# Reordering of the first projection unit: weight prefetch in half-blocks, a third early raw weight block, earlier bias table load, and a new product order

A Trainium2 kernel in Tile, reviewed for correctness before it was run.

## The reference

~~~python
import math
import jax, jax.numpy as jnp
from jax import lax
import numpy as np
D_MODEL = 1024
BATCH = 1
SEQ = 2048
DEPTH = 1
HEAD_DIM = 64
HEADS_PER_GROUP = 8
ATTN_GROUPS = ((128, 1), (512, 4), (2048, 16))
N_GROUPS = len(ATTN_GROUPS)
N_ATTN_HEADS = N_GROUPS * HEADS_PER_GROUP
ATTN_WIDTH = HEADS_PER_GROUP * HEAD_DIM
QKV_WIDTH = N_GROUPS * 3 * ATTN_WIDTH
BLOCK = 128
POOL_WINDOWS = (2, 4, 8, 16)
POOL_GROUPS = len(POOL_WINDOWS)
POOL_WIDTH = D_MODEL // 2
PGW = POOL_WIDTH // POOL_GROUPS
NUM_BUCKETS = 32
MAX_DISTANCE = 2048
EPS = 1e-6
SPLIT_SIZES = (QKV_WIDTH, ATTN_WIDTH, POOL_WIDTH, POOL_WIDTH, D_MODEL, D_MODEL)
SPLIT_POINTS = (QKV_WIDTH,
                QKV_WIDTH + ATTN_WIDTH,
                QKV_WIDTH + ATTN_WIDTH + POOL_WIDTH,
                QKV_WIDTH + ATTN_WIDTH + 2 * POOL_WIDTH,
                QKV_WIDTH + ATTN_WIDTH + 2 * POOL_WIDTH + D_MODEL)
IN_WIDTH = QKV_WIDTH + ATTN_WIDTH + 2 * POOL_WIDTH + 2 * D_MODEL
kernel_name = "hybrid_dilated_attn_pool_gated_block"
def rmsnorm(x, g):
    xf = x.astype(jnp.float32)
    y = xf * lax.rsqrt(jnp.mean(xf * xf, axis=-1, keepdims=True) + EPS)
    return (y * g.astype(jnp.float32)).astype(x.dtype)
def t5_bucket(n):
    max_exact = NUM_BUCKETS // 2
    nf = jnp.maximum(n, 1).astype(jnp.float32)
    large = max_exact + (jnp.log(nf / max_exact) / math.log(MAX_DISTANCE / max_exact)
                         * (NUM_BUCKETS - max_exact)).astype(jnp.int32)
    large = jnp.minimum(large, NUM_BUCKETS - 1)
    return jnp.where(n < max_exact, n, large)
def to_sub(t, dil):
    B, S = t.shape[:2]
    L = S // dil
    t = t.reshape((B, L, dil) + t.shape[2:])
    t = jnp.moveaxis(t, 2, 1)
    return t.reshape((B * dil, L) + t.shape[3:])
def from_sub(t, B, dil):
    L = t.shape[1]
    t = t.reshape((B, dil, L) + t.shape[2:])
    t = jnp.moveaxis(t, 1, 2)
    return t.reshape((B, L * dil) + t.shape[3:])
def dilated_window_attention(q, k, v, dil, n_back, bias_g):
    B, S, H, Dh = q.shape
    L = S // dil
    nb = -(-L // BLOCK)
    pad = nb * BLOCK - L
    Bd = B * dil
    def sub(t):
        return jnp.pad(to_sub(t, dil), ((0, 0), (0, pad), (0, 0), (0, 0)))
    def band(t):
        tp = jnp.pad(t, ((0, 0), (BLOCK, 0), (0, 0), (0, 0)))
        prev = tp[:, :-BLOCK].reshape(Bd, nb, BLOCK, H, Dh)
        cur = t.reshape(Bd, nb, BLOCK, H, Dh)
        return jnp.concatenate([prev, cur], axis=2)
    qb = sub(q).reshape(Bd, nb, BLOCK, H, Dh)
    kb = band(sub(k))
    vb = band(sub(v))
    i = jnp.arange(BLOCK)[:, None]
    j = jnp.arange(2 * BLOCK)[None, :]
    dist = BLOCK + i - j
    band_ok = (dist >= 0) & (dist <= n_back)
    key_ok = (jnp.arange(nb)[:, None, None] * BLOCK - BLOCK + j[None]) >= 0
    mask = band_ok[None] & key_ok
    bucket = t5_bucket(jnp.clip(dist, 0, n_back) * dil)
    bias = jnp.transpose(bias_g[bucket].astype(jnp.float32), (2, 0, 1))
    logits = jnp.einsum('znqhd,znkhd->znhqk', qb, kb).astype(jnp.float32) * (HEAD_DIM ** -0.5)
    logits = jnp.where(mask[None, :, None], logits + bias[None, None], -jnp.inf)
    m = jnp.max(logits, axis=-1, keepdims=True)
    p = jnp.exp(logits - m)
    denom = jnp.sum(p, axis=-1)
    o = jnp.einsum('znhqk,znkhd->znqhd', p.astype(vb.dtype), vb).astype(jnp.float32)
    o = o / jnp.moveaxis(denom, 2, 3)[..., None]
    lse = jnp.moveaxis(m[..., 0] + jnp.log(denom), 2, 3)
    o = o.reshape(Bd, nb * BLOCK, H, Dh)[:, :L]
    lse = lse.reshape(Bd, nb * BLOCK, H)[:, :L]
    return from_sub(o, B, dil), from_sub(lse, B, dil)
def multiscale_pool(u):
    B, S, C = u.shape
    uf = u.astype(jnp.float32)
    csp = jnp.pad(jnp.cumsum(uf, axis=1), ((0, 0), (1, 0), (0, 0)))
    t = jnp.arange(S)
    outs = []
    for g, win in enumerate(POOL_WINDOWS):
        cg = csp[:, :, g * PGW:(g + 1) * PGW]
        lo = jnp.maximum(t + 1 - win, 0)
        s = cg[:, 1:] - cg[:, lo]
        cnt = jnp.minimum(t + 1, win).astype(jnp.float32)
        outs.append(s / cnt[None, :, None])
    return jnp.concatenate(outs, axis=-1) - uf
def setup_inputs(seed: int = 0) -> dict:
    key = jax.random.key(seed)
    ks = jax.random.split(key, 14)
    f32 = jnp.float32
    nrm = lambda k, shape, s: (jax.random.normal(k, shape, f32) * s).astype(f32)
    return {
        "x": nrm(ks[0], (BATCH, SEQ, D_MODEL), 1.0),
        "c": nrm(ks[1], (BATCH, D_MODEL), 1.0),
        "norm_g": 1.0 + nrm(ks[2], (DEPTH, D_MODEL), 0.05),
        "w_ada": nrm(ks[3], (DEPTH, D_MODEL, 3 * D_MODEL), 0.5 * D_MODEL ** -0.5),
        "b_ada": nrm(ks[4], (DEPTH, 3 * D_MODEL), 0.01),
        "w_in": nrm(ks[5], (DEPTH, D_MODEL, IN_WIDTH), D_MODEL ** -0.5),
        "pool_w": nrm(ks[6], (DEPTH, POOL_GROUPS, PGW, PGW), PGW ** -0.5),
        "pool_scale": 1.0 + nrm(ks[7], (DEPTH, POOL_WIDTH), 0.1),
        "w_attn_br": nrm(ks[8], (DEPTH, ATTN_WIDTH, D_MODEL), ATTN_WIDTH ** -0.5),
        "w_pool_br": nrm(ks[9], (DEPTH, POOL_WIDTH, D_MODEL), POOL_WIDTH ** -0.5),
        "w_out": nrm(ks[10], (DEPTH, D_MODEL, D_MODEL), D_MODEL ** -0.5),
        "rel_bias": nrm(ks[11], (NUM_BUCKETS, N_ATTN_HEADS), 0.5),
        "final_g": 1.0 + nrm(ks[12], (D_MODEL,), 0.05),
    }
def reference(x, c, norm_g, w_ada, b_ada, w_in, pool_w, pool_scale, w_attn_br, w_pool_br, w_out, rel_bias, final_g):
    B, S, D = x.shape
    for l in range(DEPTH):
        mod = c @ w_ada[l] + b_ada[l]
        shift, scale, gate = jnp.split(mod, 3, axis=-1)
        h = rmsnorm(x, norm_g[l]) * (1.0 + scale[:, None]) + shift[:, None]
        proj = h @ w_in[l]
        qkv, z_attn, u_pool, z_pool, g_attn, g_pool = jnp.split(proj, SPLIT_POINTS, axis=-1)
        qkv = qkv.reshape(B, S, N_GROUPS, 3, HEADS_PER_GROUP, HEAD_DIM)
        outs, lses = [], []
        for gi, (win, dil) in enumerate(ATTN_GROUPS):
            bias_g = rel_bias[:, gi * HEADS_PER_GROUP:(gi + 1) * HEADS_PER_GROUP]
            o, lse = dilated_window_attention(qkv[:, :, gi, 0], qkv[:, :, gi, 1], qkv[:, :, gi, 2],
                                              dil, win // dil, bias_g)
            outs.append(o)
            lses.append(lse)
        wts = jax.nn.softmax(jnp.stack(lses, axis=0), axis=0)
        attn = jnp.sum(wts[..., None] * jnp.stack(outs, axis=0), axis=0)
        attn = attn.reshape(B, S, ATTN_WIDTH).astype(x.dtype)
        y_attn = (attn * jax.nn.silu(z_attn)) @ w_attn_br[l]
        pooled = multiscale_pool(u_pool).reshape(B, S, POOL_GROUPS, PGW)
        mixed = jnp.einsum('bsgc,gce->bsge', pooled, pool_w[l].astype(jnp.float32))
        mixed = (mixed.reshape(B, S, POOL_WIDTH) * pool_scale[l]).astype(x.dtype)
        y_pool = (mixed * jax.nn.silu(z_pool)) @ w_pool_br[l]
        merged = jax.nn.sigmoid(g_attn) * y_attn + jax.nn.sigmoid(g_pool) * y_pool
        x = x + gate[:, None] * (merged @ w_out[l])
    return rmsnorm(x, final_g)
_drawn_inputs = setup_inputs
def setup_inputs(seed=0):
    import zlib
    import numpy as np
    out = dict(_drawn_inputs(seed))
    spreads = {}
    factors = {'norm_g': 3.259, 'b_ada': 8.0}
    for name, (base, spread) in spreads.items():
        noise = np.random.default_rng([zlib.crc32(name.encode()), seed]).standard_normal(out[name].shape)
        drawn = base * np.exp(spread * noise) if base else spread * noise
        out[name] = __import__('jax').numpy.asarray(drawn.astype(out[name].dtype))
    for name, factor in factors.items():
        out[name] = (out[name] * factor).astype(out[name].dtype)
    return out
~~~

## The kernel before

This version passed the check below.

Parts that the change does not touch are left out, as marked.

~~~python
from contextlib import ExitStack
from itertools import chain, islice
import numpy as np
import concourse.bass as bass
import concourse.tile as tile
from concourse import mybir
from concourse.masks import make_identity
from concourse._compat import with_exitstack
F32 = mybir.dt.float32
F32R = mybir.dt.float32r
AF = mybir.ActivationFunctionType
ALU = mybir.AluOpType
AX = mybir.AxisListType
PSUM = bass.MemoryType.PSUM
DRAM = bass.MemoryType.DRAM
P = 128
S = 2048
D = 1024
HALF = 1024
KC = D // P
NH = 8
EPS = 1e-6
NEG = -1e30
OFF_Z, OFF_U, OFF_ZP, OFF_GA, OFF_GP = 4608, 5120, 5632, 6144, 7168
WINS = (2, 4, 8, 16)
STEP = (1, 4, 8)
NHIST = (1, 4, 8)
GORDER = (1, 2, 0)
PAD = 16
FW = 383
RW = 132
NBIG = 34
def buckets():
    n = np.arange(S + 1)
    nf = np.maximum(n, 1).astype(np.float32)
    large = 16 + (np.log(nf / np.float32(16)) / np.float32(np.log(S / 16)) * np.float32(16)).astype(np.int32)
    return np.where(n < 16, n, np.minimum(large, 31))
def bucket_table():
    bucket = buckets()
    tab = np.zeros((33, 3, FW), np.float32)
    for g in range(3):
        for s in range(FW):
# ... lines 43 to 45 left out
            else:
                tab[32, g, s] = NEG
    return tab
def prev_masks():
    k, q = np.arange(P)[:, None], np.arange(P)[None]
    return np.concatenate([k > q, (k + q) % 2 == 1], axis=1).astype(np.float32)
def stream():
    seq = []
    for hp in range(4):
        for g in GORDER:
            b = g * 1536 + hp * P
            seq += [("in", b + 512, "col"), ("in", b, "col"), ("in", b + 1024, "col")]
    seq += [("in", OFF_U + c * P, "col") for c in range(4)]
    seq += [("in", OFF_ZP + c * P, "col") for c in range(4)]
    for off, br in ((OFF_GP, "pbr"), (OFF_GA, "abr")):
        if br == "abr":
            seq += [("in", OFF_Z + c * P, "col") for c in range(4)]
        for u in range(4):
            seq += [("in", off + u * 256, "col"), (br, u * 256, "wide0"), ("in", off + u * 256 + P, "col")]
    seq += [("out", n * 256, k) for n in range(4) for k in ("wide0", "wide1")]
    return seq
def pack_weights(w):
    res = []
    for src, c0, kind in stream():
        a = w[src].reshape(-1, P, w[src].shape[1])
        if kind == "col":
            a = a[:, :, c0:c0 + P]
        else:
            k0 = 4 * int(kind[-1])
            a = a[k0:k0 + 4, :, c0:c0 + 256]
        res.append(a.transpose(1, 0, 2).reshape(P, 1024))
    return np.stack(res)
def tview(ap, g, t):
    if g == 0:
        return ap[:, t * P:(t + 1) * P]
    if g == 1:
        n, r = divmod(t, 4)
        return ap[:, 512 * n + r:512 * (n + 1):4]
    return ap[:, t::8]
def by_tile(ap, g):
    return ap if g == 0 else ap.rearrange("p (i r) -> p r i", r=STEP[g])
def kslot(g, t):
    if g == 1:
        n, r = divmod(t, 4)
        return r * 256 + n * P
    return t * P
def run(*gens):
    for g in gens:
        for _ in g:
            pass
def weave(main, n_main, side, n_side, skip=0):
    done = 0
    for i, _ in enumerate(main):
        while i >= skip and done < (i + 1 - skip) * n_side // (n_main - skip):
            done += 1
            next(side, None)
def mixed(main, side):
    for _ in main:
        next(side, None)
        yield
@with_exitstack
def block_kernel(ctx: ExitStack, tc: tile.TileContext, x, cols, b_gate, w_ada, wpk, pool_w, rel_bias, final_g, onehot,
                 cntw, prevs, out):
    nc = tc.nc
    const = ctx.enter_context(tc.tile_pool(name="const", bufs=1))
    big = ctx.enter_context(tc.tile_pool(name="big", bufs=NBIG))
    wp = ctx.enter_context(tc.tile_pool(name="wp", bufs=1))
    att = ctx.enter_context(tc.tile_pool(name="att", bufs=2))
    sm = ctx.enter_context(tc.tile_pool(name="sm", bufs=4))
    dram = ctx.enter_context(tc.tile_pool(name="dram", bufs=1, space=DRAM))
    ps_mm = ctx.enter_context(tc.tile_pool(name="ps_mm", bufs=2, space=PSUM))
    ps_qk = ctx.enter_context(tc.tile_pool(name="ps_qk", bufs=2, space=PSUM))
    ps_t = ctx.enter_context(tc.tile_pool(name="ps_t", bufs=1, space=PSUM))
    ps_o = ctx.enter_context(tc.tile_pool(name="ps_o", bufs=1, space=PSUM))
    et = mybir.EngineType
    start = ExitStack()
    start.enter_context(tc.manual_schedule(engines={et.PE, et.SP, et.DVE, et.Activation, et.Pool}))
    cnt = [0]
    pending_stores = []
    freed = []
    def store(dst, src, wait=4):
        pending_stores.append([wait, dst, src])
    def tick(n=1):
        for p in pending_stores:
            p[0] -= n
        freed[:] = [i - 1 for i in freed]
        while freed and freed[0] <= 0:
            freed.pop(0)
            fetch_part()
        while pending_stores and pending_stores[0][0] <= 0:
            _, dst, src = pending_stores.pop(0)
            nc.sync.dma_start(out=dst, in_=src)
    def b4(dtype=F32, name="b", n=HALF):
        cnt[0] += 1
        return big.tile([P, n], dtype, name=f"{name}{cnt[0]}", tag="b")
    def mm():
        return ps_mm.tile([P, HALF], F32, name="mm", tag="mm")
    def tp():
        return ps_t.tile([P, 512], F32, name="tp", tag="tp")
    seq = stream()
    n_blocks = len(seq)
    first_out = n_blocks - 8
    order = (list(range(n_blocks)) + list(range(first_out, n_blocks))) * 2
    raws, parts, state = {}, {}, {"raw": 0, "part": 0, "used": 0}
    def fetch_raw():
        i = state["raw"]
        if i < len(order):
            t = wp.tile([P, HALF], F32, name="wraw", tag="wraw", bufs=2)
            nc.sync.dma_start(out=t, in_=wpk[order[i]])
            raws[i] = t
            state["raw"] += 1
    def fetch_part(copy=nc.vector.tensor_copy):
        i = state["part"]
        if i >= 2 * len(order):
            return
        b, q = divmod(i, 2)
        raw = raws[b][:, q * 512:(q + 1) * 512]
        hi = wp.tile([P, 512], F32R, name="whi", tag="whi", bufs=6)
        lo = wp.tile([P, 512], F32R, name="wlo", tag="wlo", bufs=6)
        copy(out=hi, in_=raw)
        nc.gpsimd.tensor_tensor(out=lo, in0=raw, in1=hi.bitcast(F32), op=ALU.subtract)
        parts[i] = (hi, lo)
        state["part"] += 1
        if q == 1:
            del raws[b]
            fetch_raw()
    def take(kind):
        b = state["used"]
        state["used"] += 1
        assert seq[order[b]][2] == kind, (seq[order[b]], kind)
        n = P if kind == "col" else 256
        res = []
        for q in range(2):
            hi, lo = parts.pop(2 * b + q)
            res += [(hi[:, i:i + n], lo[:, i:i + n]) for i in range(0, 512, n)]
        return res
    def free():
        freed.append(2)
    def split(dst_hi, dst_lo, src, eng=nc.gpsimd):
        nc.scalar.copy(out=dst_hi, in_=src)
        eng.tensor_tensor(out=dst_lo, in0=src, in1=dst_hi.bitcast(F32), op=ALU.subtract)
    def mm3(ps, wparts, mparts, csl=slice(0, P), frees=True):
        nk = len(wparts)
        for k in range(nk):
            whi, wlo = wparts[k][0][:, csl], wparts[k][1][:, csl]
            mhi, mlo = mparts[k]
            for j, (w, m) in enumerate(((whi, mhi), (whi, mlo), (wlo, mhi))):
                for n in range(2):
                    nc.tensor.matmul(ps[:, n * 512:(n + 1) * 512], lhsT=w, rhs=m[:, n * 512:(n + 1) * 512],
                                     start=(k == 0 and j == 0), stop=(k == nk - 1 and j == 2))
            if frees and k in (nk // 2 - 1, nk - 1):
                free()
            tick()
            yield
    ident = const.tile([P, P], F32, name="ident")
    make_identity(nc, ident)
    ones = const.tile([P, P], F32, name="ones")
    nc.vector.memset(ones, 1.0)
    col = const.tile([P, 36], F32, name="col")
    nc.sync.dma_start(out=col, in_=cols)
    c_col, ng_col, bsh_col, bsc_col, psc_col = (col[:, a:b] for a, b in ((0, 8), (8, 16), (16, 24), (24, 32), (32, 36)))
    cw = const.tile([P, 4, 16], F32, name="cw")
    prevm = const.tile([P, 2, P], mybir.dt.bfloat16, name="prevm")
    mhalf = const.tile([P, 1], F32, name="mhalf")
    nc.vector.memset(mhalf, -0.5)
    def load_x(h, p, dst):
        nc.sync.dma_start(out=dst, in_=x[h * HALF + p * P:h * HALF + (p + 1) * P, :])
    def rstd(ssq, eng=nc.vector):
        ms = sm.tile([P, 1], F32, name="ms")
        eng.tensor_scalar(out=ms, in0=ssq, scalar1=1.0 / D, scalar2=EPS, op0=ALU.mult, op1=ALU.add)
        r = sm.tile([P, 1], F32, name="r")
        nc.gpsimd.tensor_tensor(out=r, in0=ms, in1=mhalf, op=ALU.pow)
        return r
    def new_x(h, p):
        xt = b4(name="x")
        load_x(h, p, xt)
        return xt
    def x_norm(xt):
        junk = att.tile([P, D], mybir.dt.bfloat16, name="junk", tag="l", bufs=3)
        ssq = sm.tile([P, 1], F32, name="ssq")
        nc.scalar.activation(out=junk, in_=xt, func=AF.Square, accum_out=ssq)
        r = rstd(ssq, nc.gpsimd)
        nc.vector.tensor_scalar(out=xt, in0=xt, scalar1=r, scalar2=None, op0=ALU.mult)
        return xt
    btab = dram.tile([3, NH, P, 256], F32, name="btab")
    fd = dram.tile([3, NH, FW], F32, name="fd")
    rb = const.tile([33, 24], F32, name="rb")
    nc.vector.memset(rb, 1.0)
    nc.sync.dma_start(out=rb[0:32, :], in_=rel_bias)
    oh = b4(name="oh")
    oh2 = b4(name="oh")
    nc.sync.dma_start(out=oh[0:33, :2 * FW], in_=onehot[:, :2 * FW])
    nc.sync.dma_start(out=oh2[0:33, :FW], in_=onehot[:, 2 * FW:])
    def offset_rows():
        for g in range(3):
            src = oh2[0:33, :FW] if g == 2 else oh[0:33, g * FW:(g + 1) * FW]
            ps = bank(g)
            nc.tensor.matmul(ps[0:NH, :FW], lhsT=rb[:, g * NH:(g + 1) * NH], rhs=src, start=True, stop=True)
            f = b4(name="fs")[:NH, :FW]
            nc.scalar.copy(out=f, in_=ps[0:NH, :FW])
            nc.sync.dma_start(out=fd[g], in_=f)
    def bias_tables():
        for g in GORDER:
            src = bass.AP(tensor=fd.tensor, offset=fd.offset + g * NH * FW + 127, ap=[[FW, NH], [-1, P], [1, 256]])
            nc.sync.dma_start(out=btab[g], in_=src)
    wav = w_ada.rearrange("(k p) n -> p k n", p=P)
    def bank(i):
        if i % 4 < 2:
            return ps_qk.tile([P, 512], F32, name="hp", tag="qk")
        return tp() if i % 4 == 2 else ps_o.tile([P, 512], F32, name="ops", tag="ops")
    def transposed_x(tiles, p0, hp_):
        n = len(tiles) * P
        for k in range(KC):
            ps = bank(k)
            for j, xt in enumerate(tiles):
                nc.tensor.transpose(ps[:, j * P:(j + 1) * P], xt[:, k * P:(k + 1) * P], ident)
            if len(hp_) == k:
                hp_.append((b4(F32R, "hhi"), b4(F32R, "hlo")))
            hi, lo = (t[:, p0 * P:p0 * P + n] for t in hp_[k])
            t = att.tile([P, 512], F32, name="hraw", tag="l", bufs=3)[:, :n]
            nc.scalar.activation(out=t, in_=ps[:, :n], func=AF.Identity, scale=gmul[:, k:k + 1],
                                 bias=shift_c[:, k:k + 1])
            nc.vector.tensor_copy(out=hi, in_=t)
            (nc.gpsimd if k % 2 else nc.vector).tensor_tensor(out=lo, in0=t, in1=hi.bitcast(F32), op=ALU.subtract)
            yield
    xT = [b4(name="xT") for _ in range(KC)]
    def raw_x(q, k):
        ps = bank(k)
        for j in range(4):
            nc.tensor.transpose(ps[:, j * P:(j + 1) * P], xs[4 * q + j][:, k * P:(k + 1) * P], ident)
        nc.scalar.copy(out=xT[k][:, q * 512:(q + 1) * 512], in_=ps)
    shift_c = const.tile([P, KC], F32, name="shift_c")
    scale_c = const.tile([P, KC], F32, name="scale_c")
    gmul = const.tile([P, KC], F32, name="gmul")
    hparts = []
    xs = [new_x(0, p) for p in range(8)]
    def ada_load(b):
        ts = []
        for q in range(4):
            t = b4(name="wada")
            for j in range(2):
                nc.sync.dma_start(out=t.rearrange("p (k j n) -> p k j n", j=2, n=256)[:, :, j, :],
                                  in_=wav[:, 2 * q:2 * q + 2, j * D + b * 256:j * D + b * 256 + 256])
            ts.append(t)
        return ts
    def ada_add(acc, t, k):
        if k == 0:
            nc.vector.tensor_scalar(out=acc, in0=t, scalar1=c_col[:, 0:1], scalar2=None, op0=ALU.mult)
        else:
            nc.vector.scalar_tensor_tensor(out=acc, in0=t, scalar=c_col[:, k:k + 1], in1=acc, op0=ALU.mult, op1=ALU.add)
    def ada_sum(ts, acc, ks):
        for k in ks:
            ada_add(acc, ts[k // 2][:, (k % 2) * 512:(k % 2) * 512 + 512], k)
    def ada_columns(b, acc):
        ps = bank(2 + b % 2)
        for i in range(4):
            nc.tensor.matmul(ps[:, i:i + 1], lhsT=acc[:, i * P:(i + 1) * P], rhs=ones[:, 0:1], start=(i == 0),
                             stop=(i == 3))
        bs = slice(2 * b, 2 * b + 2)
        nc.vector.tensor_tensor(out=scale_c[:, bs], in0=ps[:, 2:4], in1=bsc_col[:, bs], op=ALU.add)
        nc.vector.scalar_tensor_tensor(out=gmul[:, bs], in0=scale_c[:, bs], scalar=1.0, in1=ng_col[:, bs], op0=ALU.add,
                                       op1=ALU.mult)
        nc.vector.tensor_tensor(out=shift_c[:, bs], in0=ps[:, 0:2], in1=bsh_col[:, bs], op=ALU.add)
    def h_chunk(k, eng):
        t = xT[k]
        nc.scalar.activation(out=t, in_=t, func=AF.Identity, scale=gmul[:, k:k + 1], bias=shift_c[:, k:k + 1])
        hi, lo = b4(F32R, "hhi"), b4(F32R, "hlo")
        nc.scalar.copy(out=hi, in_=t)
        eng.tensor_tensor(out=lo, in0=t, in1=hi.bitcast(F32), op=ALU.subtract)
        hparts.append((hi, lo))
    def tile_constants():
        pm = b4(name="pm", n=2 * P)
        nc.sync.dma_start(out=pm, in_=prevs)
        nc.gpsimd.tensor_copy(out=prevm.rearrange("k m q -> k (m q)"), in_=pm)
    def next_h(hp_, tiles):
        for p in range(0, 8, 2):
            for i, _ in enumerate(transposed_x(tiles[p:p + 2], p, hp_)):
                if p and p < 6 and i in (3, 4):
                    x_norm(tiles[p + i - 1])
                yield
            if p < 4:
                tiles += [new_x(1, p + 4), new_x(1, p + 5)]
    kh = [[dram.tile([NHIST[g], P, 2, P], F32, name=f"kh{g}_{q}") for q in range(4)] for g in range(3)]
    vh = [[dram.tile([NHIST[g], P, P], F32, name=f"vh{g}_{q}") for q in range(4)] for g in range(3)]
    attn_d = [dram.tile([P, 4, HALF], F32, name=f"attn_d{h}") for h in range(2)]
    rows = [[dram.tile([HALF, 2, RW], F32, name=f"rows{h}_{q}") for q in range(4)] for h in range(2)]
    ucar = const.tile([P, 4, PAD], F32, name="ucar")
    gate_d = dram.tile([P, D], F32, name="gate_d")
    def first_unit(res):
        g = GORDER[0]
        blocks = [ada_load(0)]
        fetch_raw()
        fetch_raw()
        for b in range(1, 4):
            blocks.append(ada_load(b))
        accs = [b4(name="ada")[:, :512] for _ in range(4)]
        for p in range(6):
            x_norm(xs[p])
        for k in range(2):
            raw_x(0, k)
        x_norm(xs[6])
        ada_sum(blocks[0], accs[0], range(2))
        for k in range(2, 4):
            raw_x(0, k)
        x_norm(xs[7])
        for k in range(4, 8):
            raw_x(0, k)
        offset_rows()
        ada_sum(blocks[0], accs[0], range(2, 8))
        for k in range(8):
            raw_x(1, k)
        ada_columns(0, accs[0])
        for _ in range(6):
            fetch_part()
        ada_sum(blocks[1], accs[1], range(2))
        wts = [take("col") for _ in range(3)]
        kp, qp = mm(), mm()
        vp = [ps_qk.tile([P, 512], F32, name="vp", tag="qk") for _ in range(2)]
        dsts = [[kp[:, :512], kp[:, 512:]], [qp[:, :512], qp[:, 512:]], vp]
        def products(k, bs):
            hhi, hlo = hparts[k]
            for b in bs:
                whi, wlo = wts[b][k]
                for j, (w, m) in enumerate(((whi, hhi), (whi, hlo), (wlo, hhi))):
                    for n in range(2):
                        nc.tensor.matmul(dsts[b][n], lhsT=w, rhs=m[:, n * 512:(n + 1) * 512],
                                         start=(k == 0 and j == 0), stop=(k == KC - 1 and j == 2))
        for b in range(4):
            h_chunk(2 * b, nc.gpsimd if 0 < b < 3 else nc.vector)
            if b < 3:
                ada_sum(blocks[b + 1], accs[b + 1], range(4 if b else 2, 8))
            if b < 2:
                ada_sum(blocks[b + 2], accs[b + 2], range(4))
            h_chunk(2 * b + 1, nc.gpsimd if b < 3 else nc.vector)
            if 0 < b < 3:
                ada_columns(b + 1, accs[b + 1])
            products(2 * b, range(2))
            if b == 0:
                ada_columns(b + 1, accs[b + 1])
            products(2 * b, range(2, 3))
            tick()
            products(2 * b + 1, range(3))
            if b % 2:
                for _ in range(3):
                    free()
            tick()
        tick()
        bias_tables()
        nc.sync.dma_start(out=cw, in_=cntw)
        put_k(0, g, 0, kp, res)
        put_q(g, qp, res)
        vT = res["vT"] = b4(name="vT")
        for n in range(2):
            nc.scalar.copy(out=vT.rearrange("p (r n i) -> p n r i", r=4, n=2)[:, n],
                           in_=vp[n].rearrange("p (i r) -> p r i", r=4))
        load_bias(g, 0, res)
    def by_slot(t, g):
        return t if g == 0 else t.rearrange("p (r i) -> p r i", r=STEP[g])
    def put_k(h, g, hp, ps, res):
        nh = NHIST[g]
        khi, klo = b4(F32R, "khi"), b4(F32R, "klo")
        nc.scalar.copy(out=by_slot(khi, g), in_=by_tile(ps, g))
        nc.vector.tensor_tensor(out=by_slot(klo, g), in0=by_tile(ps, g), in1=by_slot(khi, g).bitcast(F32),
                                op=ALU.subtract)
        if h == 0:
            for i, t in enumerate((khi, klo)):
                if g == 1:
                    src = t.rearrange("p (r n i) -> p r n i", r=4, n=2)[:, :, 1, :]
                else:
                    src = t[:, HALF - nh * P:].rearrange("p (t i) -> p t i", i=P)
                store(kh[g][hp][:, :, i, :].rearrange("t p i -> p t i"), src.bitcast(F32))
        res["k"] = khi, klo
    def put_q(g, ps, res):
        qhi, qlo = b4(F32R, "qhi"), b4(F32R, "qlo")
        nc.scalar.activation(out=by_slot(qhi, g), in_=by_tile(ps, g), func=AF.Copy, scale=0.125)
        nc.vector.scalar_tensor_tensor(out=by_slot(qlo, g), in0=by_tile(ps, g), scalar=0.125,
                                       in1=by_slot(qhi, g).bitcast(F32), op0=ALU.mult, op1=ALU.subtract)
        res["q"] = qhi, qlo
    def load_bias(g, hp, res):
        bt = res["bias"] = att.tile([P, 2, 256], F32, name="bias", tag="bias", bufs=2)
        nc.sync.dma_start(out=bt, in_=btab[g, 2 * hp:2 * hp + 2].rearrange("h q k -> q h k"))
    def unit(h, g, hp, hparts, res):
        ps = mm()
        yield from mm3(ps, take("col"), hparts)
        put_k(h, g, hp, ps, res)
        ps = mm()
        yield from mm3(ps, take("col"), hparts)
        put_q(g, ps, res)
        load_bias(g, hp, res)
        ps = mm()
        yield from mm3(ps, take("col"), hparts)
        vT = res["vT"] = b4(name="vT")
        nc.scalar.copy(out=by_slot(vT, g), in_=by_tile(ps, g))
    def attention(h, g, hp, res):
        ks, qs = res["k"], res["q"]
        v = b4(name="v")
        vcur = [v[:, t * P:(t + 1) * P] for t in range(8)]
        bt = res["bias"]
        edge = lambda t: g == 2 or (g == 1 and t < 4) or (g == 0 and t == 0)
        st = [{} for _ in range(8)]
        if g == 0:
            attnT = b4(name="attnT")
        def prefetch(t):
            if t >= 8:
                return
            d = st[t]
            d["prev"] = None
            if h == 1 and edge(t):
                ht = {0: 0, 1: t % 4, 2: t}[g]
                d["kh"] = att.tile([P, 2, 256], F32R, name="khist", tag="khist", bufs=3)
                nc.sync.dma_start(out=d["kh"][:, :, 0:P].bitcast(F32), in_=kh[g][hp][ht])
                k0 = kslot(g, t)
                for i in range(2):
                    nc.sync.dma_start(out=d["kh"][:, i, P:256].bitcast(F32), in_=ks[i][:, k0:k0 + P].bitcast(F32))
                d["prev"] = att.tile([P, P], F32, name="vhist", tag="vhist", bufs=4)
                nc.sync.dma_start(out=d["prev"], in_=vh[g][hp][ht])
            elif not edge(t):
                d["prev"] = vcur[t - (1, 4)[g]]
        def flip(q):
            ps = tp()
            for t in range(4 * q, 4 * q + 4):
                k0 = kslot(g, t)
                nc.tensor.transpose(ps[:, (t % 4) * P:(t % 4) * P + P], res["vT"][:, k0:k0 + P], ident)
            nc.scalar.copy(out=v[:, q * 512:(q + 1) * 512], in_=ps)
            for t in range(4 * q, 4 * q + 4) if h == 0 else ():
                i = t - 8 + NHIST[g]
                if i >= 0 and g < 2:
                    store(vh[g][hp][i], vcur[t])
                elif i >= 0:
                    for j in range(2):
                        store(vh[g][hp][i][1 - j::2], vcur[t][j::2])
        def logits(t):
            d = st[t]
            if g == 0:
                d["row3"] = sm.tile([P, 3, RW], F32, name="row3", tag="row3", bufs=5)
                nc.sync.dma_start(out=d["row3"][:, 0:2, :], in_=rows[h][hp][t * P:(t + 1) * P])
                d["rw"] = d["row3"][:, 2, :]
            else:
                d["rw"] = sm.tile([P, RW], F32, name="row", tag="row", bufs=5)
            nk = d["nk"] = P if h == 0 and edge(t) else 256
            l = d["l"] = att.tile([P, 2, 256], F32, name="l", tag="l", bufs=3)
            rw = d["rw"]
            k0 = kslot(g, t)
            if nk == P:
                keys = [k[:, k0:k0 + P] for k in ks]
            elif not edge(t):
                keys = [k[:, k0 - P:k0 + P] for k in ks]
            else:
                keys = [d["kh"][:, i, :] for i in range(2)]
            qt = [q[:, k0:k0 + P] for q in qs]
            qks = [ps_qk.tile([P, 512], F32, name="qk", tag="qk") for _ in range(2)]
            for j, (qi, ki) in enumerate(((0, 0), (1, 0), (0, 1))):
                for i in range(2):
                    a = slice(64 * i, 64 * i + 64)
                    nc.tensor.matmul(qks[i][:, :nk], lhsT=qt[qi][a], rhs=keys[ki][a], start=(j == 0), stop=(j == 2))
            nm = rw[:, 128:130]
            for i in range(2):
                nc.vector.tensor_tensor_reduce(out=l[:, i, :nk], in0=qks[i][:, :nk], in1=bt[:, i, 256 - nk:],
                                               scale=-1.0, scalar=1e38, op0=ALU.add, op1=ALU.min,
                                               accum_out=nm[:, i:i + 1])
            for i in range(2):
                nc.scalar.activation(out=l[:, i, :nk], in_=l[:, i, :nk], func=AF.Exp, scale=-1.0,
                                     bias=nm[:, i:i + 1], accum_out=rw[:, 130 + i:131 + i])
            if nk == 256:
                prev, cur = l[:, :, 0:P], l[:, :, P:256]
                if g < 2:
                    d["far"] = sm.tile([P, 2], F32, name="far")
                    junk = att.tile([P, P], mybir.dt.bfloat16, name="dot", tag="dot", bufs=1)
# ... lines 514 to 521 left out
        def transposed(t):
# ... lines 523 to 527 left out
            pT = d["pT"] = att.tile([P, 2, 2, P], F32, name="pT", tag="pT", bufs=2)
            nc.scalar.copy(out=pT[:, 1], in_=pps)
            if nk == 256:
                m = prevm[:, g // 2, :].unsqueeze(1).broadcast_to([P, 2, P])
                nc.gpsimd.tensor_tensor(out=pT[:, 0], in0=pT[:, 1], in1=m, op=ALU.mult)
                nc.gpsimd.tensor_tensor(out=pT[:, 1], in0=pT[:, 1], in1=pT[:, 0], op=ALU.subtract)
                if g < 2:
                    vd = d["vd"] = att.tile([P, P], F32, name="vd", tag="vd", bufs=2)
                    nc.gpsimd.tensor_tensor(out=vd, in0=d["prev"], in1=vcur[t], op=ALU.subtract)
        def output(t):
            d = st[t]
            ops = ps_o.tile([P, 512], F32, name="ops", tag="ops")
# ... lines 540 to 554 left out
            if g:
# ... lines 556 to 561 left out
                store(dst, rw, 2)
                return
            row = d["row3"]
            nm, den = row[:, :, 128:130], row[:, :, 130:132]
            mn = sm.tile([P, 1, 2], F32, name="mn")
            nc.vector.tensor_reduce(out=mn.rearrange("p o h -> p (o h)"), in_=nm.rearrange("p g h -> p h g"),
                                    axis=AX.X, op=ALU.min)
            e = sm.tile([P, 3, 2], F32, name="e")
            nc.vector.tensor_tensor(out=e, in0=mn.broadcast_to([P, 3, 2]), in1=nm, op=ALU.subtract)
            nc.scalar.activation(out=e, in_=e, func=AF.Exp)
            wd = sm.tile([P, 3, 2], F32, name="wd")
            nc.vector.tensor_tensor(out=wd, in0=e, in1=den, op=ALU.mult)
            sd = sm.tile([P, 1, 2], F32, name="sd")
# ... lines 575 to 582 left out
        def joined(t):
            aps = tp() if t < 7 else ps_o.tile([P, 512], F32, name="ops", tag="ops")
            nc.tensor.transpose(aps[:, :P], st[t]["row3"][:, 0, 0:P], ident)
            nc.scalar.copy(out=attnT[:, t * P:(t + 1) * P], in_=aps[:, :P])
        prefetch(0)
        prefetch(1)
# ... lines 589 to 608 left out
    def sigmoid(ps):
        s = b4(name="sg")
        nc.scalar.activation(out=s, in_=ps, func=AF.Sigmoid)
        return s
    def msplit(m, eng=nc.gpsimd):
        hi, lo = b4(F32R, "mhi"), b4(F32R, "mlo")
        nc.scalar.copy(out=hi, in_=m)
        eng.tensor_tensor(out=lo, in0=m, in1=hi.bitcast(F32), op=ALU.subtract)
        return [(hi[:, j * 512:(j + 1) * 512], lo[:, j * 512:(j + 1) * 512]) for j in range(2)]
    def branch(hparts, gated, merged, mparts=None):
        add = bool(merged)
        if not add:
            merged += [[], []]
        for u in range(4):
# ... lines 623 to 625 left out
            for j in range(2):
                ps = mm()
                yield from mm3(ps, take("col"), hparts)
                sg = sigmoid(ps)
                if j == 0:
                    wb = take("wide0")
                elif u == 3 and add:
                    for i in range(3):
# ... lines 634 to 637 left out
                for q in range(2):
# ... lines 639 to 641 left out
                    else:
                        nc.vector.tensor_tensor(out=sg[:, psl], in0=ps[:, psl], in1=sg[:, psl], op=ALU.mult)
                        m = merged[q][u][:, msl]
                        (nc.vector if u == 3 else nc.gpsimd).tensor_tensor(out=m, in0=m, in1=sg[:, psl], op=ALU.add)
        if add:
            mparts += msplit(merged[0][3])
    def pool_in(h, hparts, pooled, todo):
        for gi in range(4):
            ps = mm()
            for _ in mm3(ps, take("col"), hparts):
                next(todo[0], None) if todo else None
                yield
            cur = b4(name="u0")
            nc.scalar.copy(out=cur, in_=ps)
            todo[:] = [chain(*todo, pool_sums(h, gi, cur, pooled))]
    def pool_sums(h, gi, u0, pooled):
        pad = ucar[:, gi, :]
        if h == 0:
            pad = sm.tile([P, PAD], F32, name="pad", tag="pad")
            nc.vector.memset(pad, 0.0)
            nc.vector.tensor_copy(out=ucar[:, gi, :], in_=u0[:, HALF - PAD:])
        cur = u0
        d = 1
        while d < WINS[gi]:
            nxt = b4(name="us")
            nc.vector.tensor_tensor(out=nxt[:, d:], in0=cur[:, d:], in1=cur[:, :HALF - d], op=ALU.add)
            nc.vector.tensor_tensor(out=nxt[:, :d], in0=cur[:, :d], in1=pad[:, PAD - d:], op=ALU.add)
            if 2 * d < WINS[gi]:
                npad = sm.tile([P, PAD], F32, name="pad", tag="pad")
# ... lines 671 to 684 left out
    def pool_weights():
# ... lines 686 to 689 left out
        split(pwh, pwl, pw)
        return pwh, pwl
    def pool_out(hparts, pooled, gated, pwh, pwl, todo):
        for gi in range(4):
            ps = mm()
            for _ in mm3(ps, take("col"), hparts):
                next(todo[0], None)
                yield
            assert len(pooled) > gi
# ... lines 699 to 702 left out
            for q in range(2):
                sl = slice(q * 512, (q + 1) * 512)
                ps = bank(q)
                for i, (w, m) in enumerate(((pwh, phi), (pwh, plo), (pwl, phi))):
                    nc.tensor.matmul(ps, lhsT=w[:, gsl], rhs=m[:, sl], start=(i == 0), stop=(i == 2))
                nc.vector.scalar_tensor_tensor(out=sg[:, sl], in0=ps, scalar=psc_col[:, gi:gi + 1], in1=sg[:, sl],
# ... lines 709 to 712 left out
    def attn_gate(h, hparts, gated):
        for c in range(4):
            ps = mm()
            yield from mm3(ps, take("col"), hparts)
            sg = sigmoid(ps)
            nc.vector.tensor_tensor(out=sg, in0=ps, in1=sg, op=ALU.mult)
            at = b4(name="at")
            nc.sync.dma_start(out=at, in_=attn_d[h][:, c, :])
            nc.gpsimd.tensor_tensor(out=at, in0=at, in1=sg, op=ALU.mult)
            ghi, glo = b4(F32R, "gahi"), b4(F32R, "galo")
            split(ghi, glo, at)
# ... lines 724 to 745 left out
    def out_half(h, q, mparts, rows_bc):
# ... lines 747 to 749 left out
        for p in range(4):
# ... lines 751 to 753 left out
            ssqs.append(sm.tile([P, 4], F32, name="ssq4"))
        def finish(n, p, t):
            y = ys[p][:, n * 256:(n + 1) * 256]
            (nc.gpsimd if n < 2 else nc.vector).tensor_tensor(out=y, in0=y, in1=t, op=ALU.add)
            nc.scalar.activation(out=t, in_=y, func=AF.Square, accum_out=ssqs[p][:, n:n + 1])
        def normed(p):
            y = ys[p]
            ssq = sm.tile([P, 1], F32, name="ssq")
            nc.vector.tensor_reduce(out=ssq, in_=ssqs[p], axis=AX.X, op=ALU.add)
            r = rstd(ssq, nc.gpsimd)
            yo = b4(name="yo")
            nc.vector.tensor_tensor(out=yo, in0=y, in1=fg_bc, op=ALU.mult)
            nc.scalar.activation(out=yo, in_=yo, func=AF.Copy, scale=r)
            t0 = h * HALF + (4 * q + p) * P
            store(out[t0:t0 + P, :], yo, 2)
        for n in range(4):
            wo = take("wide0") + take("wide1")
            pst = mm()
            def product(k, p, fresh, last, pos):
                mhi, mlo = (t[:, p * P:(p + 1) * P] for t in mparts[k])
                for i, (st, mv) in enumerate(((mhi, wo[k][0]), (mhi, wo[k][1]), (mlo, wo[k][0]))):
                    nc.tensor.matmul(pst[:, pos:pos + 256], lhsT=st, rhs=mv, start=(fresh and i == 0),
                                     stop=(last and i == 2))
# ... lines 777 to 789 left out
            else:
                for p in range(4):
# ... lines 792 to 800 left out
                    t = att.tile([P, 256], F32, name="yt", tag="pT", bufs=2)
# ... lines 802 to 808 left out
    for h in range(2):
        queue, n_queue = iter(()), 0
        gates = gate_rows() if h == 0 else iter(())
        for hp in range(4):
            for g in GORDER:
                res = {}
                if not (h or hp) and g == GORDER[0]:
                    first_unit(res)
                    start.close()
                    ctx.enter_context(tc.manual_schedule(engines={et.PE, et.SP}))
                    tile_constants()
                else:
                    main = unit(h, g, hp, hparts, res)
                    weave(mixed(main, gates) if hp or g == GORDER[-1] else main, 24, queue, n_queue, 1)
                    run(queue)
                queue = attention(h, g, hp, res)
                n_queue = 28 if g else 36
        pooled, merged, gated = [], [], []
# ... lines 827 to 862 left out
_OUT_SHAPE = (S, D)
def kernel(**inputs):
# ... lines 865 to 884 left out
    for name, a in arrs.items():
        a = np.ascontiguousarray(a)
        arrays[f"in_{name}_dram"] = a
        args.append(nc.dram_tensor(f"in_{name}_dram", a.shape, _mybir.dt.from_np(a.dtype), kind="ExternalInput").ap())
    args.append(nc.dram_tensor("out_0_dram", _OUT_SHAPE, F32, kind="ExternalOutput").ap())
    with _tile.TileContext(nc) as tc:
        block_kernel(tc, *args)
    r = _run(nc, [arrays], core_ids=[0])
    return r.results[0]["out_0_dram"].reshape(1, S, D)
~~~

## The change

The change aims to shorten the start of the kernel. Three raw weight blocks are requested up front, the third in a slot of the `big` pool. Only the first halves of the key, query and value weights are split before the first h chunk, and the high parts of the second halves are copied on the scalar engine between the first two h chunks. The bias table of the first attention group is built and loaded early. The products run with the low part of h last, so that the matrix engine can begin before that part is ready.

~~~diff
--- before.py
+++ after.py
@@ -149,14 +149,15 @@
     raws, parts, state = {}, {}, {"raw": 0, "part": 0, "used": 0}
     def fetch_raw():
         i = state["raw"]
         if i < len(order):
-            t = wp.tile([P, HALF], F32, name="wraw", tag="wraw", bufs=2)
+            t = b4(name="wraw") if i == 2 else wp.tile([P, HALF], F32, name="wraw", tag="wraw", bufs=2)
             nc.sync.dma_start(out=t, in_=wpk[order[i]])
             raws[i] = t
             state["raw"] += 1
-    def fetch_part(copy=nc.vector.tensor_copy):
-        i = state["part"]
+    def fetch_part(i=None, copy=nc.vector.tensor_copy):
+        if i is None:
+            i = state["part"]
         if i >= 2 * len(order):
             return
         b, q = divmod(i, 2)
         raw = raws[b][:, q * 512:(q + 1) * 512]
@@ -164,22 +165,21 @@
         lo = wp.tile([P, 512], F32R, name="wlo", tag="wlo", bufs=6)
         copy(out=hi, in_=raw)
         nc.gpsimd.tensor_tensor(out=lo, in0=raw, in1=hi.bitcast(F32), op=ALU.subtract)
         parts[i] = (hi, lo)
-        state["part"] += 1
+        state["part"] = max(state["part"], i + 1)
         if q == 1:
             del raws[b]
             fetch_raw()
     def take(kind):
         b = state["used"]
         state["used"] += 1
         assert seq[order[b]][2] == kind, (seq[order[b]], kind)
         n = P if kind == "col" else 256
-        res = []
-        for q in range(2):
-            hi, lo = parts.pop(2 * b + q)
-            res += [(hi[:, i:i + n], lo[:, i:i + n]) for i in range(0, 512, n)]
-        return res
+        return halves(2 * b, n) + halves(2 * b + 1, n)
+    def halves(i, n):
+        hi, lo = parts.pop(i)
+        return [(hi[:, j:j + n], lo[:, j:j + n]) for j in range(0, 512, n)]
     def free():
         freed.append(2)
     def split(dst_hi, dst_lo, src, eng=nc.gpsimd):
         nc.scalar.copy(out=dst_hi, in_=src)
@@ -243,10 +243,10 @@
             nc.tensor.matmul(ps[0:NH, :FW], lhsT=rb[:, g * NH:(g + 1) * NH], rhs=src, start=True, stop=True)
             f = b4(name="fs")[:NH, :FW]
             nc.scalar.copy(out=f, in_=ps[0:NH, :FW])
             nc.sync.dma_start(out=fd[g], in_=f)
-    def bias_tables():
-        for g in GORDER:
+    def bias_tables(gs):
+        for g in gs:
             src = bass.AP(tensor=fd.tensor, offset=fd.offset + g * NH * FW + 127, ap=[[FW, NH], [-1, P], [1, 256]])
             nc.sync.dma_start(out=btab[g], in_=src)
     wav = w_ada.rearrange("(k p) n -> p k n", p=P)
     def bank(i):
@@ -300,8 +300,10 @@
         ps = bank(2 + b % 2)
         for i in range(4):
             nc.tensor.matmul(ps[:, i:i + 1], lhsT=acc[:, i * P:(i + 1) * P], rhs=ones[:, 0:1], start=(i == 0),
                              stop=(i == 3))
+        return ps
+    def ada_scale(b, ps):
         bs = slice(2 * b, 2 * b + 2)
         nc.vector.tensor_tensor(out=scale_c[:, bs], in0=ps[:, 2:4], in1=bsc_col[:, bs], op=ALU.add)
         nc.vector.scalar_tensor_tensor(out=gmul[:, bs], in0=scale_c[:, bs], scalar=1.0, in1=ng_col[:, bs], op0=ALU.add,
                                        op1=ALU.mult)
@@ -333,10 +335,10 @@
     gate_d = dram.tile([P, D], F32, name="gate_d")
     def first_unit(res):
         g = GORDER[0]
         blocks = [ada_load(0)]
-        fetch_raw()
-        fetch_raw()
+        for _ in range(3):
+            fetch_raw()
         for b in range(1, 4):
             blocks.append(ada_load(b))
         accs = [b4(name="ada")[:, :512] for _ in range(4)]
         for p in range(6):
@@ -353,53 +355,55 @@
         offset_rows()
         ada_sum(blocks[0], accs[0], range(2, 8))
         for k in range(8):
             raw_x(1, k)
-        ada_columns(0, accs[0])
-        for _ in range(6):
-            fetch_part()
-        ada_sum(blocks[1], accs[1], range(2))
-        wts = [take("col") for _ in range(3)]
+        ps = ada_columns(0, accs[0])
+        for i in (0, 2, 4):
+            fetch_part(i)
+        ada_scale(0, ps)
+        bias_tables(GORDER[:1])
+        load_bias(g, 0, res)
+        wts = [halves(i, P) for i in (0, 2, 4)]
+        state["used"] += 3
         kp, qp = mm(), mm()
         vp = [ps_qk.tile([P, 512], F32, name="vp", tag="qk") for _ in range(2)]
         dsts = [[kp[:, :512], kp[:, 512:]], [qp[:, :512], qp[:, 512:]], vp]
-        def products(k, bs):
+        def products(k, js):
             hhi, hlo = hparts[k]
-            for b in bs:
-                whi, wlo = wts[b][k]
-                for j, (w, m) in enumerate(((whi, hhi), (whi, hlo), (wlo, hhi))):
+            for j in js:
+                for b in range(3):
+                    w, m = (wts[b][k][j == 1], hlo if j == 2 else hhi)
                     for n in range(2):
                         nc.tensor.matmul(dsts[b][n], lhsT=w, rhs=m[:, n * 512:(n + 1) * 512],
                                          start=(k == 0 and j == 0), stop=(k == KC - 1 and j == 2))
         for b in range(4):
-            h_chunk(2 * b, nc.gpsimd if 0 < b < 3 else nc.vector)
+            h_chunk(2 * b, nc.vector if b == 0 else nc.gpsimd)
+            if b == 0:
+                for i in (1, 3, 5):
+                    fetch_part(i, nc.scalar.copy)
+                for w, q in zip(wts, (1, 3, 5)):
+                    w += halves(q, P)
+            h_chunk(2 * b + 1, nc.gpsimd if b < 3 else nc.vector)
             if b < 3:
-                ada_sum(blocks[b + 1], accs[b + 1], range(4 if b else 2, 8))
-            if b < 2:
-                ada_sum(blocks[b + 2], accs[b + 2], range(4))
-            h_chunk(2 * b + 1, nc.gpsimd if b < 3 else nc.vector)
-            if 0 < b < 3:
-                ada_columns(b + 1, accs[b + 1])
-            products(2 * b, range(2))
-            if b == 0:
-                ada_columns(b + 1, accs[b + 1])
-            products(2 * b, range(2, 3))
+                ada_sum(blocks[b + 1], accs[b + 1], range(8))
+            products(2 * b, range(3))
+            if b < 3:
+                ada_scale(b + 1, ada_columns(b + 1, accs[b + 1]))
             tick()
             products(2 * b + 1, range(3))
             if b % 2:
                 for _ in range(3):
                     free()
             tick()
         tick()
-        bias_tables()
+        bias_tables(GORDER[1:])
         nc.sync.dma_start(out=cw, in_=cntw)
         put_k(0, g, 0, kp, res)
         put_q(g, qp, res)
         vT = res["vT"] = b4(name="vT")
         for n in range(2):
             nc.scalar.copy(out=vT.rearrange("p (r n i) -> p n r i", r=4, n=2)[:, n],
                            in_=vp[n].rearrange("p (i r) -> p r i", r=4))
-        load_bias(g, 0, res)
     def by_slot(t, g):
         return t if g == 0 else t.rearrange("p (r i) -> p r i", r=STEP[g])
     def put_k(h, g, hp, ps, res):
         nh = NHIST[g]
~~~

## The check

The check is the build for the chip, then a run in the instruction-level simulator with its race detector on. The run must end, and the outputs must be finite and agree with the reference within bounds. The ways it can end:

A. it passes
B. a data race: two accesses to the same memory (SBUF, PSUM or DRAM) that nothing orders, a PSUM bank conflict among them
C. a semaphore race: a wait that different increments can meet, or an increment or clear that is not ordered with a wait and can change what the wait sees
D. deadlock or hang: instructions wait on each other for ever, whether the build finds the cycle, the simulator stops, or the run times out
E. NaN or inf turns up in an output or on the way
F. wrong values: finite, but they differ from the reference by more than the check allows
G. a read of memory that was never written or still holds another tile's data, or an access out of bounds
H. the build refuses the kernel: no space, an operand or instruction that the hardware rules do not allow, or a check of the builder such as low-precision accumulation
I. the chip stops the program with an error

## The review, before the run

**Product order.** `w, m = (wts[b][k][j == 1], hlo if j == 2 else hhi)` gives hi·hhi, lo·hhi and hi·hlo, the same three terms as before. Each `(b, n)` pair owns a PSUM bank. Its first matmul has `start` at k=0, j=0 and its last has `stop` at k=7, j=2. By the Trainium skill's PSUM page, a start clears only its own bank, so the groups do not disturb each other. Safe.

**Weight halves.** `wts` begins with k 0..3 from parts 0, 2, 4. `w += halves(q, P)` extends each list in place before `products(4, …)`. `state["part"]` ends at 6 and `state["used"]` at 3, as before. Safe.

**Modulation columns.** `ada_scale(b + 1, …)` is emitted before the next trip's `h_chunk`. The `tp`/`ops` bank is read before it is reused. Safe.

**Slots of tag "b" (34).** Just before `xT[7]` is written, these are live:
- oh 2
- xs 8
- wada 15 (one was freed by `ada_sum(…, range(2))`)
- the raw block 1
- accs 1
- xT 7

The sum is 34. The write of `xT[7]` follows the last transposes of `xs[0..3]`, which frees four slots. Tight but safe.

**Early bias.** `bias_tables(GORDER[:1])` comes after `offset_rows`, and `load_bias` follows it. Dependencies on `fd` and `btab` are tracked by Tile. Safe.

**Slots of tag "wraw" (2): the least trusted place.** The old code held two raw blocks. Each `fetch_raw()` ran right after `del raws[b]`, so its slot came from a block whose last readers were already emitted.

Now three blocks are outstanding at the start, and every odd part still fetches one more. Parts 1 and 3 release two `wraw` slots, which raws 3 and 4 take. Part 5 releases the `big` slot instead, yet raw 5 is allocated from `wraw`. It must wait for raw 3, which is released only by part 7. The surplus never goes away.

In steady state, the k=0 tick of block B emits part 2B+5 and the DMA of raw B+5. The two `wraw` slots then hold raws B+3 and B+4. Raw B+5 therefore waits for part 2B+7. The `whi`/`wlo` tags have 6 slots, holding parts 2B..2B+5, so part 2B+7 needs the slot of part 2B+1. That slot is freed only by block B's k=7 matmuls.

SP is kept in code order throughout, and so is PE: `tc.manual_schedule(engines={et.PE, et.SP})`. Every SP DMA emitted after raw B+5 is thus held until PE has finished block B.

Inside `first_unit` this resolves. Raw 5 waits for part 7, and nothing before part 7 needs a later SP transfer. Bias for group 1 is already loaded.

It does not resolve once group 0's attention is woven into `unit(0, 1, 1, …)`. With 36 side steps over 23 main steps, roughly 10 side steps fall between k=0 and k=7 of a block. `logits(t)` there issues `nc.sync.dma_start(out=d["row3"][:, 0:2, :], …)`, which is the first write of `row3` in the code. The DVE reduction writes `nm` into that same tile, and tiles of one tag are first written in code order, so it likely cannot go before the previous tile's `row3` DMA.

The cycle is:
- PE stops at the transposes of tile t, or at the next `logits` for a `qk` bank, both ahead of block B's k=7.
- These wait for the reduction and its exponential.
- The reduction likely waits for an earlier `row3` DMA on SP.
- That DMA is behind raw B+5.
- Raw B+5 waits for part 2B+7.
- Part 2B+7 waits for PE's k=7 matmuls.

Held-back `row` stores (5 slots) or the loads of `gate_rows` could close a similar cycle earlier. The scheduler should find this at build time.

**Races and numerics.** Tile orders all accesses, and the arithmetic is unchanged apart from summation order.

Chances: A 7%, B 1%, C 1%, D 86%, E 1%, F 1%, G 1%, H 2%, I 0%.

Forecast: D.

## The result

The version deadlocked.

~~~text
DeadlockException: Deadlock detected!
Tile pad_6664 (needed by I-6665, InstTensorTensor from kernel.py::675) is waiting for a slot of tag 'pad' (without tag= or offset=, a tile's tag is its name) of pool 'sm' (bufs=4); all of that tag's slots are held by pad_6248, pad_6453, pad_6459, pad_6658.
Tile wraw_1192 (needed by I-1193, InstDMACopy from kernel.py::154) is waiting for a slot of tag 'wraw' (without tag= or offset=, a tile's tag is its name) of pool 'wp' (bufs=2); all of that tag's slots are held by wraw_1035, wraw_874.
Tile whi_1351 (needed by I-1353, InstTensorCopy from kernel.py::166) is waiting for a slot of tag 'whi' (without tag= or offset=, a tile's tag is its name) of pool 'wp' (bufs=6); all of that tag's slots are held by whi_1031, whi_1125, whi_1188, whi_1254, whi_870, whi_953.
Tile tp_1284 (needed by I-1285, InstMatmult from kernel.py::472) is waiting for a slot of tag 'tp' (without tag= or offset=, a tile's tag is its name) of pool 'ps_t' (bufs=1); all of that tag's slots are held by tp_1242.
If the tiles on a line above must be live at the same time, raise bufs= for their tag or give some of them another tag.
  line 894, in kernel: with _tile.TileContext(nc) as tc:
~~~

## The repair

A later version passed the same check. Against the failing version:

~~~diff
--- before.py
+++ after.py
@@ -163,18 +163,19 @@
         raw = raws[b][:, q * 512:(q + 1) * 512]
         hi = wp.tile([P, 512], F32R, name="whi", tag="whi", bufs=6)
         lo = wp.tile([P, 512], F32R, name="wlo", tag="wlo", bufs=6)
         copy(out=hi, in_=raw)
         nc.gpsimd.tensor_tensor(out=lo, in0=raw, in1=hi.bitcast(F32), op=ALU.subtract)
         parts[i] = (hi, lo)
         state["part"] = max(state["part"], i + 1)
         if q == 1:
             del raws[b]
+        if q == 1 and b != 2:
             fetch_raw()
     def take(kind):
         b = state["used"]
         state["used"] += 1
         assert seq[order[b]][2] == kind, (seq[order[b]], kind)
         n = P if kind == "col" else 256
         return halves(2 * b, n) + halves(2 * b + 1, n)
     def halves(i, n):
         hi, lo = parts.pop(i)
@@ -235,19 +236,19 @@
     oh = b4(name="oh")
     oh2 = b4(name="oh")
     nc.sync.dma_start(out=oh[0:33, :2 * FW], in_=onehot[:, :2 * FW])
     nc.sync.dma_start(out=oh2[0:33, :FW], in_=onehot[:, 2 * FW:])
     def offset_rows():
         for g in range(3):
             src = oh2[0:33, :FW] if g == 2 else oh[0:33, g * FW:(g + 1) * FW]
             ps = bank(g)
             nc.tensor.matmul(ps[0:NH, :FW], lhsT=rb[:, g * NH:(g + 1) * NH], rhs=src, start=True, stop=True)
-            f = b4(name="fs")[:NH, :FW]
+            f = att.tile([P, 512], F32, name="fs", tag="l", bufs=3)[:NH, :FW]
             nc.scalar.copy(out=f, in_=ps[0:NH, :FW])
             nc.sync.dma_start(out=fd[g], in_=f)
     def bias_tables(gs):
         for g in gs:
             src = bass.AP(tensor=fd.tensor, offset=fd.offset + g * NH * FW + 127, ap=[[FW, NH], [-1, P], [1, 256]])
             nc.sync.dma_start(out=btab[g], in_=src)
     wav = w_ada.rearrange("(k p) n -> p k n", p=P)
     def bank(i):
         if i % 4 < 2:
@@ -329,24 +330,24 @@
                 tiles += [new_x(1, p + 4), new_x(1, p + 5)]
     kh = [[dram.tile([NHIST[g], P, 2, P], F32, name=f"kh{g}_{q}") for q in range(4)] for g in range(3)]
     vh = [[dram.tile([NHIST[g], P, P], F32, name=f"vh{g}_{q}") for q in range(4)] for g in range(3)]
     attn_d = [dram.tile([P, 4, HALF], F32, name=f"attn_d{h}") for h in range(2)]
     rows = [[dram.tile([HALF, 2, RW], F32, name=f"rows{h}_{q}") for q in range(4)] for h in range(2)]
     ucar = const.tile([P, 4, PAD], F32, name="ucar")
     gate_d = dram.tile([P, D], F32, name="gate_d")
     def first_unit(res):
         g = GORDER[0]
+        accs = [t[:, i * 512:(i + 1) * 512] for t in (b4(name="ada"), b4(name="ada")) for i in range(2)]
         blocks = [ada_load(0)]
         for _ in range(3):
             fetch_raw()
         for b in range(1, 4):
             blocks.append(ada_load(b))
-        accs = [b4(name="ada")[:, :512] for _ in range(4)]
         for p in range(6):
             x_norm(xs[p])
         for k in range(2):
             raw_x(0, k)
         x_norm(xs[6])
         ada_sum(blocks[0], accs[0], range(2))
         for k in range(2, 4):
             raw_x(0, k)
         x_norm(xs[7])
~~~

## Which parts matter

Each of these was run through the same check:

- only the part of the repair at lines 172 to 172 (from `fetch_raw()`) of the failing version: passed the check
- only the part of the repair at lines 244 to 244 (from `f = b4(name="fs")[:NH, :FW]`) of the failing version: deadlocked, as before
- only the part of the repair at lines 338 to 338 (from `blocks = [ada_load(0)]`) of the failing version: deadlocked, as before

## Why

The fault is one surplus raw block. `first_unit` now requests three, and block 2 goes to the `big` pool: `t = b4(name="wraw") if i == 2 else wp.tile(...)`. Yet `fetch_part` still ends every odd part with `del raws[b]` and `fetch_raw()`. Parts 1 and 3 free the `wraw` slots that raws 3 and 4 take. Part 5 frees the `big` slot, but the raw 5 it requests comes from `wraw`, which has two slots, both full. From then on part 2B+5 requests raw B+5 while raws B+3 and B+4 hold both slots.

The tile numbers fit this. Tiles and instructions appear to share one counter: `tp_1284` is followed by I-1285. `fetch_part` creates `hi`, `lo`, two instructions, then on an odd part a raw tile. So `whi_870`/`wraw_874`, `whi_1031`/`wraw_1035` and `whi_1188`/`wraw_1192` are odd parts 2B+1, 2B+3, 2B+5 with raws B+3, B+4, B+5. The even parts 2B+2, 2B+4 and 2B+6 are `whi_953`, `whi_1125` and `whi_1254`. `whi_1351` is part 2B+7.

In code order the waits are:

- `wraw_1192` is emitted at block B's k=0 tick. It waits for `wraw_874`, whose last reader is part 2B+7, later in the code. SP keeps code order, so every later SP transfer waits behind I-1193.
- `tp_1284` lies between block B's k=4 tick, which emits `whi_1254`, and the next block's k=0 tick. Counting lines puts 472 at the transpose in `flip`. It waits for `tp_1242`. PE keeps code order, so whatever is left of block B after I-1285 waits too.
- `whi_1351` comes at that next k=0 tick. It waits for `whi_870`, part 2B+1, which block B reads at k=4 to 7.

To close the ring, `tp_1242` must depend on some SP transfer behind I-1193. The message does not show which one, nor the value of B. One candidate is a load in `gate_rows`, if it goes into tag `b`. Tiles of one tag are first written in code order, so such a load could hold back the copy in `flip`. That function is left out, so this is not settled.

The `pad` line looks like a bystander. `pool_sums` lies thousands of numbers later. For h=0 its first pad is only a memset, so such work can run ahead until its slots are full.

The repair `if q == 1 and b != 2:` before `fetch_raw()` removes the fault. Part 5 no longer fetches. Part 7 then fetches raw 5 into the slot of raw 3, which it has just finished reading. From then on (B of 1 or more) part 2B+5 requests raw B+4, whose slot was last read by that same part. No load into `wraw` waits on later code, so this cures the cycle. That line alone passed the check.

The other two changes take slots off tag `b`: `fs` moves to `att` tag `l`, and four `accs` share two tiles. The run with line 244 alone and the run with the part at line 338 alone deadlocked as before, and the run with line 172 alone shows that the check needs neither change.

## On a chip

The build stops with the exception, so no program reaches a chip. If these slots and this SP and PE order were emitted anyway, the circular wait in the code would hang if its unsettled link is a semaphore wait too, since the Trainium skill's page on debugging hangs names unsatisfiable semaphore waits as a cause; this was not run.

## The review in hindsight

The review was right. The deciding step was to ask which pool each freed slot belongs to: "Part 5 releases the `big` slot instead, yet raw 5 is allocated from `wraw`." It then carried the surplus into steady state, with raw B+5 waiting for part 2B+7 and that part waiting for block B's k=7. The `wraw` and `whi` lines of the message match those part numbers. The passing run without the other two repair lines also bears out its finding that tag `b` has enough slots.

One link is not borne out. The review named group 0's attention in `unit(0, 1, 1, …)` and the `row3` load as the place where the ring closes. The tool shows PE held at a `flip` transpose for a `tp` slot and names no `row3` tile. The review never placed the `flip` calls or tag `b`'s first-write order among the links. Its aside that the loads of `gate_rows` "could close a similar cycle earlier" fits the message at least as well, though neither is proved.

## What to carry to other kernels

When a prefetch is deepened by placing one extra buffer in another pool, check each refill against the pool whose slot was just freed. If every release still triggers a refill from the first pool, the extra buffer becomes a permanent surplus and each later load waits on code that comes after it. On an engine kept in code order, such a load holds back everything behind it, so follow the wait through the other in-order engine and look for a ring.
